# A change to a kernel

A Trainium2 kernel in raw Bass. Each change is traced through the code before it is run; then its result is given, and at the end why.

## The inputs

From the reference program:

~~~python
D_MODEL = 1024
BATCH = 1
SEQ = 256
DEPTH = 1
SC_WIDTH = D_MODEL
CONV_K = 3
GMLP_WIDTH = D_MODEL
GMLP_GROUPS = 8
GMLP_GROUP_DIM = GMLP_WIDTH // GMLP_GROUPS
CHUNK = 128
N_EXPERTS = 32
TOP_K = 4
D_FF = D_MODEL
SWIGLU_LIMIT = 7.0
SWIGLU_ALPHA = 1.702
MOE_BLOCK = 256
NORM_EPS = 1e-6
D_IN = 3 * SC_WIDTH + 2 * GMLP_WIDTH + 2 * D_MODEL
kernel_name = "hybrid_conv_gmlp_moe_adaln_trunk"
_drawn_inputs = setup_inputs
def setup_inputs(seed: int = 0) -> dict:
    key = jax.random.key(seed)
    ks = jax.random.split(key, 19)
    def nrm(k, shape, std):
        return jax.random.normal(k, shape, jnp.float32) * std
    return {
        "x": nrm(ks[0], (BATCH, SEQ, D_MODEL), 1.0),
        "c": nrm(ks[1], (BATCH, D_MODEL), 1.0),
        "w_ada": nrm(ks[2], (DEPTH, D_MODEL, 6 * D_MODEL), 0.5 * D_MODEL ** -0.5),
        "b_ada": nrm(ks[3], (DEPTH, 6 * D_MODEL), 0.1),
        "norm_mix_g": 1.0 + nrm(ks[4], (DEPTH, D_MODEL), 0.05),
        "w_in": nrm(ks[5], (DEPTH, D_MODEL, D_IN), D_MODEL ** -0.5),
        "conv_w": nrm(ks[6], (DEPTH, CONV_K, SC_WIDTH), CONV_K ** -0.5),
        "w_spatial": nrm(ks[7], (DEPTH, GMLP_GROUPS, CHUNK, CHUNK), CHUNK ** -0.5),
        "b_spatial": 1.0 + nrm(ks[8], (DEPTH, GMLP_GROUPS, CHUNK), 0.1),
        "ln_v_g": 1.0 + nrm(ks[9], (DEPTH, GMLP_WIDTH), 0.05),
        "w_out": nrm(ks[10], (DEPTH, D_MODEL, D_MODEL), D_MODEL ** -0.5),
        "norm_ffn_g": 1.0 + nrm(ks[11], (DEPTH, D_MODEL), 0.05),
        "router_w": nrm(ks[12], (DEPTH, D_MODEL, N_EXPERTS), D_MODEL ** -0.5),
        "router_b": nrm(ks[13], (DEPTH, N_EXPERTS), 0.01),
        "w_gate_up": nrm(ks[14], (DEPTH, N_EXPERTS, D_MODEL, 2 * D_FF), D_MODEL ** -0.5),
        "b_gate_up": nrm(ks[15], (DEPTH, N_EXPERTS, 2 * D_FF), 0.02),
        "w_down": nrm(ks[16], (DEPTH, N_EXPERTS, D_FF, D_MODEL), D_FF ** -0.5),
        "b_down": nrm(ks[17], (DEPTH, N_EXPERTS, D_MODEL), 0.02),
        "final_norm_g": 1.0 + nrm(ks[18], (D_MODEL,), 0.05),
    }
def setup_inputs(seed=0):
    import zlib
    import numpy as np
    out = dict(_drawn_inputs(seed))
    spreads = {}
    factors = {'b_spatial': 3.601, 'ln_v_g': 6.097, 'router_b': 11.754, 'b_gate_up': 8.0, 'b_down': 8.0}
    for name, (base, spread) in spreads.items():
        noise = np.random.default_rng([zlib.crc32(name.encode()), seed]).standard_normal(out[name].shape)
        drawn = base * np.exp(spread * noise) if base else spread * noise
        out[name] = __import__('jax').numpy.asarray(drawn.astype(out[name].dtype))
    for name, factor in factors.items():
        out[name] = (out[name] * factor).astype(out[name].dtype)
    return out
~~~

## The kernel

This version passes the check below. Parts that the changes do not touch are left out, as marked.

~~~python
import concourse.bass as bass
from concourse import mybir
from contextlib import ExitStack
def hybrid_trunk(nc, x_in, c_in, w_ada, b_ada, norm_mix_g, w_in, conv_w, w_spatial, b_spatial, ln_v_g,
                 w_out, norm_ffn_g, router_w, router_b, w_gate_up, b_gate_up, w_down, b_down,
                 final_norm_g, out):
    f32r = mybir.dt.float32r
    f32, i32, u32, bf16 = mybir.dt.float32, mybir.dt.int32, mybir.dt.uint32, mybir.dt.bfloat16
    ALU, ACT, AX = mybir.AluOpType, mybir.ActivationFunctionType, mybir.AxisListType
    ds = bass.ds
    P = 128
    DEPTH, D, D_IN = w_in.shape
    T = x_in.shape[1]
    E = router_w.shape[2]
    FF = w_down.shape[2]
    NG = w_spatial.shape[1]
    TOP_K = 4
    LIMIT, ALPHA, EPS = 7.0, 1.702, 1e-6
    TA = T // P
    KT = D // P
    HALF = 512
    NH = D // HALF
    CAP = 32
    MAXR = T // CAP
    NQ = P // CAP
    QC = D // NQ
# ... lines 27 to 29 left out
    QW = HALF // P
    assert DEPTH == 1 and T == 2 * P and D == 2 * HALF and FF == D and NG == KT and E == 32
    SC_X, SC_B, SC_C, U_, V_, GATE_A, GATE_B = range(7)
# ... lines 33 to 37 left out
    SPLITS = 2
# ... lines 39 to 45 left out
    split_units = [n for n, u in enumerate(units) if u[0] != "ada"]
# ... lines 47 to 50 left out
    with ctx:
        def sb(name, shape, dt=f32):
            return ctx.enter_context(nc.sbuf_tensor(name, shape, dt))
        def sem(name):
            return ctx.enter_context(nc.semaphore(name))
# ... lines 56 to 69 left out
        hT = sb("hT", [P, KT, T])
        mT = sb("mT", [P, KT, T])
        x_sb = sb("x_sb", [P, TA, D])
        HV = sb("HV", [P, TA, D])
        mod = sb("mod", [P, 3, HALF])
        EW = sb("EW", [P, 3 * HALF])
        b_gu = sb("b_gu", [P, HALF])
        ident = sb("ident", [P, P])
        iota = sb("iota", [P, CAP])
        pos = sb("pos", [P, TA, E])
        wts = sb("wts", [P, TA, E])
        cols = sb("cols", [P, 5 * KT])
        stat = sb("stat", [P, 64])
# ... lines 83 to 85 left out
        accA = tmp[:, 0:D].rearrange("p (t n) -> p t n", n=T)
        accB = tmp[:, D:2 * D].rearrange("p (t n) -> p t n", n=T)
        accC = tmp[:, 2 * D:3 * D].rearrange("p (t n) -> p t n", n=T)
        ws_nat = tmp[:, 0:D].rearrange("p (g s) -> p g s", g=NG)
        bs_all = tmp[:, 3 * D:4 * D].rearrange("p (g t) -> p g t", g=NG)
# ... lines 91 to 98 stand in the diff
        rb = late[:, 7 * P + E:7 * P + 2 * E]
        cT = late[:, 7 * P + 2 * E:7 * P + 2 * E + KT]
        shm = late[:, 7 * P + 2 * E + KT:7 * P + 2 * E + 2 * KT]
        scm = late[:, 7 * P + 2 * E + 2 * KT:7 * P + 2 * E + 3 * KT]
        sig = late[:, 8 * P:8 * P + HALF]
        stmp = late[:, 8 * P + HALF:8 * P + 2 * HALF]
        junk = [tmp[:, D:2 * D], tmp[:, 2 * D:3 * D]]
# ... lines 106 to 123 stand in the diff
            return slot(n, 2).rearrange("p (k n) -> p k n", k=KT)[:, rows_, :]
        PAIRS = SLOTS // 2
        GATE, UP, DOWN = range(3)
        TURN = PAIRS
# ... lines 128 to 134 left out
        S = work[:, 0:256].rearrange("p (a s) -> p a s", a=TA)
        Sw = work[:, 256:512].rearrange("p (a s) -> p a s", a=TA)
        SwT = work[:, 512:512 + T]
        hg = work[:, 768:768 + QC]
        hTg = work[:, 1024:1024 + QC].rearrange("p (q s) -> p q s", q=KQ)
        actT = work[:, 1280:1280 + QC].rearrange("p (q s) -> p q s", q=KQ)
        wts4 = work[:, 1280:1280 + TA * P].rearrange("p (a n) -> p a n", a=TA)
        sel = work[:, 1536:1536 + P].rearrange("p (j s) -> p j s", j=4)
        work2 = hT[:, :, :].rearrange("p k t -> p (k t)")
        yw = work2[:, 0:QC]
        yr = work2[:, QC:2 * QC]
        yp = work2[:, 2 * QC:2 * QC + PARTS * QC // 2].bitcast(bf16).rearrange("p (m n) -> p m n", m=PARTS)
        ST = work2[:, 4 * QC:4 * QC + T // 2].bitcast(bf16)
        gs, sg, ua = EW[:, 0:QC], EW[:, HALF:HALF + QC], EW[:, 2 * HALF:2 * HALF + QC]
        gfin = slot(block_slot(3 * (E - 2) + UP))[:, 0:D]
# ... lines 150 to 155 stand in the diff
        s_slot = [sem(f"s_slot{n}") for n in range(RING)]
        ada_used = sem("ada_used"); split_h = sem("split_h"); split_l = sem("split_l")
        c_ident = sem("c_ident"); c_iota = sem("c_iota"); c_late = sem("c_late"); pool_step = sem("pool_step")
        ws_masked = sem("ws_masked")
        dve_step = sem("dve_step")
        act_step = sem("act_step")
# ... lines 162 to 170 left out
        sec_act = sem("sec_act")
        sec_dve = sem("sec_dve")
        sp_done = sem("sp_done"); sp_used = sem("sp_used"); m_sum = sem("m_sum"); mh_ready = sem("mh_ready"); m_ready = sem("m_ready")
        hh_ready = sem("hh_ready"); hl_ready = sem("hl_ready")
# ... lines 175 to 181 stand in the diff
        wT_ready = sem("wT_ready"); table_ready = sem("table_ready"); y_zero = sem("y_zero"); pos_moved = sem("pos_moved"); over_ready = sem("over_ready")
        y_open = sem("y_open"); dn_zero = sem("dn_zero"); yw_ready = sem("yw_ready"); st_ready = sem("st_ready"); y_cut = sem("y_cut"); y_rest = sem("y_rest")
        s_block = [[sem(f"s_block{r}{q}") for q in range(4)] for r in range(PAIRS)]
        s_ready = sem("s_ready"); sw_ready = sem("sw_ready"); sel_ready = sem("sel_ready")
        gathered = sem("gathered"); hg_ready = sem("hg_ready"); hTg_done = sem("hTg_done")
# ... lines 187 to 196 left out
        out_v = w_out[0].rearrange("(k p) n -> p k n", p=P)
        gu_v = w_gate_up[0].rearrange("e (q k p) n -> e q p k n", k=2, p=P)
        dn_v = w_down[0].rearrange("e (q k p) n -> e q p k n", k=2, p=P)
        SS, VAR, STD, RST = 0, 4, 6, 8
# ... lines 201 to 206 stand in the diff
            return dve_order.index((h, s, b)) + 1
        act_order = [(h, s, b) for h in range(NH) for s in SECTIONS if s in (SC_C, GATE_A, U_, GATE_B) for b in range(2)]
        def act_bank(h, s, b):
            return act_order.index((h, s, b)) + 1
# ... lines 211 to 219 left out
        def part_of(t, c):
            k = KT // SPLITS
# ... lines 222 to 224 left out
        def _(sp):
            sp.dma_start(rows[4 * KT:5 * KT, :], c_in[0].rearrange("(k p) -> k p", p=P)).then_inc(s_rows, 16)
            sp.dma_start(rows[0:KT, :], norm_mix_g[0].rearrange("(k p) -> k p", p=P)).then_inc(s_rows, 16)
            sp.dma_start(rows[KT:4 * KT, :], conv_w[0].rearrange("j (k p) -> (j k) p", p=P)).then_inc(s_rows, 16)
            sp.dma_start(x_sb[:, :, :], x_in[0].rearrange("(a p) n -> p a n", p=P)).then_inc(s_x, 16)
            for n, (kind, s, h) in enumerate(units):
                if n >= RING:
                    m = n - RING
                    if m in ada_units:
                        sp.wait_ge(ada_used, ada_units.index(m) + 1)
                    else:
                        sp.wait_ge(split_l, SPLITS * (split_units.index(m) + 1))
# ... lines 237 to 243 left out
                if n == split_units[0]:
                    k = KT // SPLITS
                    sp.dma_start(dst[:, 0:k, :], src[:, 0:k, :]).then_inc(s_first, 16)
                    sp.dma_start(dst[:, k:KT, :], src[:, k:KT, :]).then_inc(s_slot[n % RING], 16)
                else:
                    sp.dma_start(dst, src).then_inc(s_slot[n % RING], 16)
                if n == split_units[1]:
                    sp.dma_start(ws_nat, w_spatial[0].rearrange("g t s -> t g s")).then_inc(s_ws, 16)
                    sp.dma_start(bs_all, b_spatial[0].partition_broadcast(P)).then_inc(s_bs, 16)
                    sp.dma_start(lng, ln_v_g[0].partition_broadcast(P)).then_inc(s_lng, 16)
                if n == split_units[3]:
                    for j in range(4):
                        sp.dma_start(mod[32 * j:32 * j + 32, 1:3, :], ba[j][1:3].partition_broadcast(32)).then_inc(s_bada_rest, 16)
                if n == split_units[5]:
                    gf = norm_ffn_g[0].rearrange("(j n) -> j n", j=NH)
                    for j in range(NH):
                        sp.dma_start(gffn[32 * j:32 * j + 32, :], gf[j].partition_broadcast(32)).then_inc(s_gffn, 16)
                    sp.dma_start(rw, router_w[0].rearrange("(k p) e -> p k e", p=P)).then_inc(s_rw, 16)
                    sp.dma_start(rb, router_b[0].partition_broadcast(P)).then_inc(s_rw, 16)
                    sp.dma_start(b_gu[:, :], b_gate_up[0].rearrange("e (j n) -> (e j) n", j=4)).then_inc(s_bgu, 16)
                    sp.wait_ge(cols_ready, 1)
                    sp.dma_start(b_dn[0:E, :], b_down[0]).then_inc(s_bdn, 16)
            def load(b, e, qs=range(4)):
                src = (gu_v[e, :, :, :, 0:FF], gu_v[e, :, :, :, FF:2 * FF], dn_v[e, :, :, :, :])[b % 3]
# ... lines 268 to 278 stand in the diff
            load(2, 0, (2, 3))
            load(3, 1, (0, 1))
            sp.wait_ge(mix_done, TA * NH)
            load(3, 1, (2, 3))
            load(4, 1)
            sp.wait_ge(table_ready, 1)
            load(1, 0, (3,))
            with sp.Fori(0, TURNS) as i:
                for b in range(PAIRS, PAIRS + 3 * TURN):
                    sp.wait_ge(released, 3 * TURN * i + b - PAIRS + 1)
                    load(b, TURN * i + b // 3)
            b = 3 * E - 1
            sp.wait_ge(released, b - PAIRS + 1)
            load(b, E - 1)
            sp.wait_ge(released, 3 * (E - 2) + UP + 1)
            sp.dma_start(gfin, final_norm_g[:].partition_broadcast(P)).then_inc(s_gfin, 16)
            for a in range(TA):
                sp.wait_ge(o_ready, NH * (a + 1))
                sp.dma_start(out[0, a * P:(a + 1) * P, :], x_sb[:, a, :]).then_inc(s_out, 16)
            sp.wait_ge(s_out, 16 * TA)
# ... lines 299 to 336 left out
        def _(act):
            A = nc.scalar.activation
            for j in range(4):
                act.dma_start(mod[32 * j:32 * j + 32, 0, :], ba[j][0].partition_broadcast(32)).then_inc(s_bada, 16)
            act.wait_ge(s_x, 16)
            for a in range(TA):
                A(junk[a], x_sb[:, a, :], ACT.Square, accum_out=stat[:, SS + a:SS + a + 1]).then_inc(x_sq, 1)
            act.wait_ge(x_var, 1)
            A(stat[:, STD:STD + TA], stat[:, VAR:VAR + TA], ACT.Sqrt).then_inc(x_std, 1)
            act.wait_ge(cols_ready, 1)
            A(cT, cols[:, 4 * KT:5 * KT], ACT.Silu).then_inc(silu_done, 1)
            def split_high(j, cs=range(SPLITS)):
                n = split_units[j]
                src = raw_slot(n).rearrange("p (k n) -> p k n", k=KT)
                for c in cs:
# ... lines 352 to 357 left out
                    A(part_of(wh[j % 2], c), part_of(src, c), ACT.Copy).then_inc(split_h, 1)
# ... lines 359 to 361 left out
            for k in range(KT // 2, KT):
                A(hf[:, k, :], B[k // 2][:, T * (k % 2):T * (k % 2) + T], ACT.Identity,
                  scale=scm[:, k:k + 1], bias=shm[:, k:k + 1]).then_inc(hT_act, 1)
            act.wait_ge(hT_dve, KT // 2)
            A(part_of(hh, 0), part_of(hf, 0), ACT.Copy).then_inc(hh_ready, 1)
            act.wait_ge(hT_act, KT // 2)
            A(part_of(hh, 1), part_of(hf, 1), ACT.Copy).then_inc(hh_ready, 1)
            split_high(0, (1,))
            split_high(1)
            for h in range(NH):
                split_high(2 + h)
                for a in range(TA):
                    act.wait_ge(v_done, NH * h + a + 1)
                    A(HV[:, a, h * HALF:(h + 1) * HALF], B[4 + 2 * h + a][:, :], ACT.Gelu,
                      accum_out=stat[:, VS + 2 * a + h:VS + 2 * a + h + 1]).then_inc(v_gelu, 1)
            act.wait_ge(v_mu, 1)
            for a in range(TA):
                A(junk[a], HV[:, a, :], ACT.Square, bias=stat[:, NMU + a:NMU + a + 1],
                  accum_out=stat[:, VSS + a:VSS + a + 1]).then_inc(v_sq, 1)
            act.wait_ge(v_var, 1)
            A(stat[:, VSTD:VSTD + TA], stat[:, VVAR:VVAR + TA], ACT.Sqrt).then_inc(v_std, 1)
            def m_high(h, b):
                act.wait_ge(m_sum, 2 * h + b + 1)
                A(mh[:, 4 * h + 2 * b:4 * h + 2 * b + 2, :], accB[:, 2 * b:2 * b + 2, :], ACT.Copy).then_inc(mh_ready, 1)
            for h in range(NH):
                for n, s in enumerate(SECTIONS):
                    for b in range(2):
# ... lines 389 to 397 left out
                        if s == SC_C:
# ... lines 399 to 402 left out
                            A(accA[:, 2 * b:2 * b + 2, :], bank.rearrange("p (t n) -> p t n", n=T), ACT.Copy).then_inc(sec_act, 1)
                        elif s == U_:
                            if h > 0:
                                act.wait_ge(m_sum, 2 * (h - 1) + b + 1)
                            A(accC[:, 2 * b:2 * b + 2, :], bank.rearrange("p (t n) -> p t n", n=T), ACT.Gelu).then_inc(sec_act, 1)
                        else:
# ... lines 409 to 412 left out
                            if s == GATE_B:
                                act.wait_ge(sec_dve, dve_bank(h, GATE_A, 1) if b == 0 else dve_bank(h, GATE_B, 0))
                            A(sig, bank, ACT.Sigmoid).then_inc(sec_act, 1)
                m_high(h, 1)
# ... lines 417 to 442 stand in the diff
                n = act.snap(rnd, min_val=0, max_val=ALL_ROUNDS)
                act.wait_ge(gmin_ready, n + 1)
                A(sg, gs, ACT.Sigmoid, scale=ALPHA).then_inc(sig_ready, 1)
                if not last:
                    act.wait_ge(gathered, n + 2)
                    A(hg, Db[:, 0:QC], ACT.Copy).then_inc(hg_ready, 1)
                act.wait_ge(actT_done, n + 1)
                A(actT, Xb[:, 0:QC].rearrange("p (q s) -> p q s", q=KQ), ACT.Copy).then_inc(actT_ready, 1)
                act.wait_ge(swT_done, n + 1)
                A(SwT, Ub[:, 0:T], ACT.Copy, accum_out=stat[:, WSL:WSL + 1]).then_inc(swT_ready, 1)
                act.wait_ge(down_done, n + 1)
                act.wait_ge(swT_ready, n + 2)
                A(yw, Db[:, 0:QC], ACT.Copy, scale=stat[:, WSL:WSL + 1]).then_inc(yw_ready, 1)
                act.reg_add(rnd, rnd, 1)
            def expert(e, last=False):
                more = act.value_load(rounds[0:1, ds(e, 1)], min_val=0, max_val=MAXR - 1)
# ... lines 459 to 462 left out
            act.wait_ge(table_ready, 1)
# ... lines 464 to 468 left out
            for h in range(NH):
                act.wait_ge(gf_done, h + 1)
                A(HV[:, 0, h * HALF:(h + 1) * HALF], B[4 + h][:, :], ACT.Copy).then_inc(gf_sb, 1)
            for n in range(TA * NH):
                act.wait_ge(x3_ready, n + 1)
                a, h = n // NH, n % NH
                A(EW[:, HALF * (n % 2):HALF * (n % 2) + HALF], x_sb[:, a, h * HALF:(h + 1) * HALF], ACT.Square,
                  accum_out=stat[:, SS3 + 2 * a + h:SS3 + 2 * a + h + 1]).then_inc(x3_sq, 1)
                act.wait_ge(x3_sq, n + 1)
                if n % NH == NH - 1:
                    act.wait_ge(x3_var, a + 1)
                    A(stat[:, STD3 + a:STD3 + a + 1], stat[:, VAR3 + a:VAR3 + a + 1], ACT.Sqrt).then_inc(x3_std, 1)
        @block.vector
        def _(dve):
            V = nc.vector
            steps = [0]
            def step(ins):
                steps[0] += 1
                ins.then_inc(dve_step, 1)
                dve.wait_ge(dve_step, steps[0])
            dve.wait_ge(x_sq, TA)
            V.tensor_scalar(stat[:, VAR:VAR + TA], stat[:, SS:SS + TA], 1.0 / D, EPS, ALU.mult, ALU.add).then_inc(x_var, 1)
            dve.wait_ge(x_std, 1)
            step(V.reciprocal(stat[:, RST:RST + TA], stat[:, STD:STD + TA]))
            for a in range(TA):
                V.tensor_scalar(HV[:, a, :], x_sb[:, a, :], stat[:, RST + a:RST + a + 1], None, ALU.mult).then_inc(xn_ready, 1)
# ... lines 495 to 497 left out
            V.tensor_copy(cond, cT.unsqueeze(2).broadcast_to([P, KT, 32])).then_inc(cond_ready, 1)
            def add_bias(i):
# ... lines 500 to 504 left out
                V.tensor_tensor(mod[:, i, :], B[7][:, :], mod[:, i, :], ALU.add).then_inc(mod_ready, 1)
# ... lines 506 to 510 left out
            V.scalar_tensor_tensor(scm.rearrange("p (j q) -> p j q", j=NH), mt[:, 2:4, :, 0], 1.0,
                                   cols[:, 0:KT].rearrange("p (j q) -> p j q", j=NH), ALU.add, ALU.mult).then_inc(scale_ready, 1)
# ... lines 513 to 534 left out
            V.tensor_scalar(stat[:, NMU:NMU + TA], stat[:, NMU:NMU + TA], -1.0 / D, None, ALU.mult).then_inc(v_mu, 1)
            dve.wait_ge(v_sq, TA)
            V.tensor_scalar(stat[:, VVAR:VVAR + TA], stat[:, VSS:VSS + TA], 1.0 / D, EPS, ALU.mult, ALU.add).then_inc(v_var, 1)
# ... lines 538 to 540 left out
            for a in range(TA):
                step(V.tensor_scalar(HV[:, a, :], HV[:, a, :], stat[:, NMU + a:NMU + a + 1],
                                     stat[:, VRST + a:VRST + a + 1], ALU.add, ALU.mult))
                V.tensor_tensor(HV[:, a, :], HV[:, a, :], lng, ALU.mult).then_inc(v_ready, 1)
# ... lines 545 to 551 left out
            for h in range(NH):
                for n, s in enumerate(SECTIONS):
                    for b in range(2):
# ... lines 555 to 561 left out
                        if s == SC_X:
# ... lines 563 to 566 left out
                            V.tensor_tensor(accA[:, two, :], accA[:, two, :], bank, ALU.mult).then_inc(sec_dve, 1)
# ... lines 568 to 574 left out
                        elif s == SC_B:
                            dve.wait_ge(sec_done, m + 1)
                            V.tensor_tensor(accB[:, two, :], accB[:, two, :], bank, ALU.mult).then_inc(sec_dve, 1)
                            dve.wait_ge(sec_dve, dve_bank(h, s, b))
                        elif s == GATE_A:
                            dve.wait_ge(sec_act, act_bank(h, s, b))
                            V.tensor_tensor(accB[:, two, :], accB[:, two, :], tiles(sig), ALU.mult).then_inc(sec_dve, 1)
                        elif s == U_:
                            c = 2 * h + b
                            dve.wait_ge(sp_done, c + 1)
                            bias = bs_all[:, 4 * h + 2 * b:4 * h + 2 * b + 2, :].unsqueeze(2).broadcast_to([P, 2, TA, P])
                            V.tensor_tensor(stmp.rearrange("p (t a n) -> p t a n", t=2, a=TA),
                                            B[6][:, :].rearrange("p (t a n) -> p t a n", t=2, a=TA), bias, ALU.add).then_inc(sp_used, 1)
                            dve.wait_ge(sp_used, c + 1)
                            dve.wait_ge(sec_act, act_bank(h, s, b))
                            step(V.tensor_tensor(accC[:, two, :], accC[:, two, :], tiles(stmp), ALU.mult))
                        elif s == GATE_B:
                            dve.wait_ge(sec_act, act_bank(h, s, b))
                            V.tensor_tensor(accC[:, two, :], accC[:, two, :], tiles(sig), ALU.mult).then_inc(sec_dve, 1)
                            dve.wait_ge(sec_dve, dve_bank(h, s, b))
                            V.tensor_tensor(accB[:, two, :], accB[:, two, :], accC[:, two, :], ALU.add).then_inc(m_sum, 1)
                    if s == U_:
# ... lines 597 to 637 stand in the diff
            for a in range(TA):
                step(V.max_index(topi[:, a, :], top[:, a, :], logits[:, a, :]))
            step(V.tensor_copy(topf, topi))
            oh = onehot.rearrange("p (a j) e -> p a j e", a=TA)
            for a in range(TA):
# ... lines 643 to 663 stand in the diff
                                    pos[:, a, ds(e, 1)], None, ALU.is_equal).then_inc(s_ready, 1)
            def select_weighted(e):
                for a in range(TA):
                    V.tensor_scalar(Sw[:, a, :].rearrange("p (g s) -> p g s", g=NQ), iota[:, :].unsqueeze(1).broadcast_to([P, NQ, CAP]),
                                    pos[:, a, ds(e, 1)], wts[:, a, ds(e, 1)], ALU.is_equal, ALU.mult).then_inc(sw_ready, 1)
            def select_bias(e):
                V.tensor_copy(sel, ident[:, ds(4 * e, 4)].unsqueeze(2).broadcast_to([P, 4, CAP])).then_inc(sel_ready, 1)
# ... lines 671 to 677 stand in the diff
            select_weighted(0)
            select_bias(0)
            dve.wait_ge(hTg_done, 1)
            V.tensor_copy(hTg, G[:, 0:QC].rearrange("p (q s) -> p q s", q=KQ)).then_inc(hTg_ready, 1)
            rnd = dve.alloc_register("dve_round")
            dve.reg_mov(rnd, 0)
            dve.wait_ge(table_ready, 1)
            def one_round(e, follower, last=False):
                n = dve.snap(rnd, min_val=0, max_val=ALL_ROUNDS)
                if not last:
                    dve.wait_ge(sw_ready, TA * n + TA)
                    V.tensor_scalar(pos[:, :, ds(e, 1)], pos[:, :, ds(e, 1)], -float(CAP), None, ALU.add).then_inc(pos_moved, 1)
                    dve.wait_ge(gathered, n + 1)
# ... lines 691 to 693 left out
                V.tensor_scalar(gs, G[:, 0:QC], LIMIT, None, ALU.min).then_inc(gmin_ready, 1)
                dve.wait_ge(sig_ready, n + 1)
                V.tensor_tensor(gs, gs, sg, ALU.mult).then_inc(gs_ready, 1)
                dve.wait_ge(up_done, n + 1)
                V.tensor_scalar(ua, Ub[:, 0:QC], LIMIT, -LIMIT, ALU.min, ALU.max).then_inc(clip_done, 1)
                dve.wait_ge(gs_ready, n + 1)
                dve.wait_ge(clip_done, n + 1)
                V.scalar_tensor_tensor(ua, ua, 1.0, gs, ALU.add, ALU.mult).then_inc(act_ready, 1)
                if not last:
                    dve.wait_ge(hTg_done, n + 2)
                    V.tensor_copy(hTg, G[:, 0:QC].rearrange("p (q s) -> p q s", q=KQ)).then_inc(hTg_ready, 1)
# ... lines 705 to 731 left out
            for a in range(TA):
                for g in range(NQ):
                    cs = slice(g * QC, (g + 1) * QC)
                    dve.wait_ge(gf_sb, NH if a else g * QC // HALF + 1)
                    step(V.tensor_tensor(HV[:, 1, cs], Yb[g][:, a * QC:(a + 1) * QC], HV[:, 0, cs], ALU.mult))
                    ins = V.tensor_tensor(x_sb[:, a, cs], x_sb[:, a, cs], HV[:, 1, cs], ALU.add)
# ... lines 738 to 742 left out
            for a in range(TA):
# ... lines 744 to 750 left out
                for h in range(NH):
                    cs = slice(h * HALF, (h + 1) * HALF)
# ... lines 753 to 755 left out
        def _(pe):
            M = nc.tensor.matmul
            TR = nc.tensor.transpose
            def arrived(n):
                pe.wait_ge(s_slot[n % RING], 16 * (n // RING + 1))
            def split_ready(j, k):
                if k % (KT // SPLITS) == 0:
                    pe.wait_ge(split_l, SPLITS * j + k // (KT // SPLITS) + 1)
# ... lines 764 to 769 left out
            TR(B[6][:, 0:5 * KT], rows, ident[0:5 * KT, 0:5 * KT]).then_inc(rowsT_done, 1)
# ... lines 771 to 797 left out
            for h in range(NH):
                if h == 0:
                    pe.wait_ge(scale_ready, 1)
                for c in range(SPLITS):
                    if h == 0:
                        pe.wait_ge(hl_ready, c + 1)
                    for a in range(TA):
# ... lines 805 to 808 left out
                        if c == SPLITS - 1:
                            t.then_inc(v_done, 1)
            pe.wait_ge(ws_masked, 1)
            for g in range(NG):
                t = TR(B[2 + g // 4][:, P * (g % 4):P * (g % 4) + P], ws_nat[:, g, :], ident[:, :])
            t.then_inc(wsT_done, 1)
            def spatial(c):
                if c == 0:
                    pe.wait_ge(v_ready, TA)
                    pe.wait_ge(v_gelu, TA * NH)
                else:
                    pe.wait_ge(sp_used, c)
                for g in (2 * c, 2 * c + 1):
                    for a in range(TA):
                        o = T * (g % 2) + P * a
                        t = M(B[6][:, o:o + P], HV[:, a, g * P:(g + 1) * P], wsT[:, g, :], start=True, stop=True)
                t.then_inc(sp_done, 1)
            for h in range(NH):
# ... lines 827 to 834 stand in the diff
                        if m >= 4 and m < 6:
                            pe.wait_ge(v_gelu, m - 3)
                        if m >= 6:
                            m0 = m - 6
# ... lines 839 to 843 left out
                        for tt in range(2):
                            for k in range(KT):
                                split_ready(j, k)
                                cs = slice(P * (2 * b + tt), P * (2 * b + tt) + P)
# ... lines 848 to 857 stand in the diff
            for h in range(NH):
                j = NH + NS * NH + h
                for ks in (range(0, KT - 2), range(KT - 2, KT)):
                    for a in range(TA):
                        for k in ks:
                            if h + a == 0 and k % 2 == 0:
                                pe.wait_ge(m_ready, k // 2 + 1)
                            split_ready(j, k)
                            ts = slice(a * P, (a + 1) * P)
                            t = product(B[TA * h + a][:, :], k, (mh[:, k, ts], ml[:, k, ts]), (wh[j % 2][:, k, :], wl[j % 2][:, k, :]))
                        if ks[-1] == KT - 1:
# ... lines 869 to 910 stand in the diff
                        t = M(Db[CAP * g:CAP * g + CAP, 0:QC], S[:, a, CAP * g:CAP * g + CAP], HV[:, a, g * QC:(g + 1) * QC],
                              start=(a == 0), stop=(a == TA - 1))
                t.then_inc(gathered, 1)
            def turn(dst, src, signal):
                for q in range(KQ):
                    t = TR(dst[:, P * q:P * q + P], src[:, P * q:P * q + P], ident[:, :])
                t.then_inc(signal, 1)
            def open_sum(g):
# ... lines 919 to 940 stand in the diff
            pe.reg_mov(rnd, 0)
            def stream(dst, src, b, uses, first):
                for k in range(KT):
                    if k % 2 == 0:
                        pe.wait_ge(s_block[b % PAIRS][k // 2], 16 * uses)
                    for g in range(NQ):
                        t = M(dst[CAP * g:CAP * g + CAP, 0:QC], src[:, k % KQ, CAP * (k // KQ):CAP * (k // KQ) + CAP],
                              w_half(block_slot(b), k)[:, g * QC:(g + 1) * QC], start=(first and k == 0), stop=(k == KT - 1))
                return t
            def bias(dst, j0):
                ts = [M(dst[CAP * g:CAP * g + CAP, 0:QC], sel[:, j0 + g // 2, :], b_gu[:, QC * (g % 2):QC * (g % 2) + QC],
                        start=True, stop=False) for g in range(NQ)]
                return ts[0]
            def scatter():
                for a in range(TA):
                    for m in range(PARTS):
                        for g in range(NQ):
                            rows_ = slice(CAP * g, CAP * g + CAP)
# ... lines 959 to 961 left out
            def one_round(e, b, turns, done, last=False):
# ... lines 963 to 967 left out
                stream(G, hTg, b + GATE, uses[GATE], False).then_inc(gate_done, 1)
# ... lines 969 to 973 left out
                if not last:
                    pe.wait_ge(yw_ready, n + 1)
                    pe.wait_ge(s_ready, TA * n + 2 * TA)
# ... lines 977 to 984 left out
                if not last:
                    pe.wait_ge(hg_ready, n + 2)
# ... lines 987 to 992 left out
                stream(Db, actT, b + DOWN, uses[DOWN], True).then_inc(down_done, 1)
# ... lines 994 to 1034 left out
~~~

## The check

Each version is built for the chip and then run in the instruction-level simulator with its race detector on. The run must end, and the outputs must be finite and agree with the reference within bounds. A version can fail by a data race, a semaphore race, a deadlock, NaN or inf, wrong values, a read of memory that it has not written, or a refusal by the build. The simulator fills memory that was never written with NaN and refuses most reads of bytes that still belong to an earlier tile.

## Change 1, to the kernel above

~~~diff
--- before.py
+++ after.py
@@ -91,8 +91,8 @@
         wsT = tmp[:, 4 * D:5 * D].rearrange("p (g t) -> p g t", g=NG)
         lng = tmp[:, 5 * D:6 * D]
         late = tmp[:, 6 * D:8 * D]
-        below = late[:, 0:P]
-        ones = late[:, P:2 * P]
+        below = late[:, 0:P // 2].bitcast(bf16)
+        ones = late[:, P:P + P // 2].bitcast(bf16)
         rw = late[:, 3 * P:3 * P + KT * E].rearrange("p (k e) -> p k e", k=KT)
         cond = late[:, 5 * P:5 * P + KT * 32].rearrange("p (k r) -> p k r", k=KT)
         stack = late[:, 7 * P:7 * P + E]
@@ -106,18 +106,21 @@
         hf = tmp[:, D:3 * D].rearrange("p (k t) -> p k t", t=T)
         rows = EW[0:5 * KT, HALF:HALF + P]
         gffn = EW[0:64, 2 * HALF:3 * HALF]
+        gffn_all = EW[:, 2 * HALF:3 * HALF]
+        gate = [sig, stmp]
         b_dn = EW[:, 0:2 * HALF]
         part = EW[:, 2 * HALF:2 * HALF + T]
         wT = EW[:, 2 * HALF + T:2 * HALF + 2 * T]
         onehot = mod[:, 0, 0:8 * E].rearrange("p (n e) -> p n e", e=E)
         logits = mod[:, 0, 8 * E:10 * E].rearrange("p (a e) -> p a e", a=TA)
-        mask = mod[:, 0, 10 * E:12 * E].rearrange("p (a e) -> p a e", a=TA)
+        mask = mod[:, 0, 10 * E:11 * E].bitcast(bf16).rearrange("p (a e) -> p a e", a=TA)
         top = mod[:, 0, 12 * E:12 * E + 16].rearrange("p (a j) -> p a j", a=TA)
         topi = mod[:, 0, 12 * E + 16:12 * E + 32].bitcast(u32).rearrange("p (a j) -> p a j", a=TA)
         topf = mod[:, 0, 12 * E + 32:12 * E + 48].rearrange("p (a j) -> p a j", a=TA)
         topw = mod[:, 0, 12 * E + 48:12 * E + 56].rearrange("p (a j) -> p a j", a=TA)
         negm = mod[:, 0, 12 * E + 56:12 * E + 58]
         esum = mod[:, 0, 12 * E + 58:12 * E + 60]
+        shl = mod[:, 0, 12 * E + 64:13 * E + 64]
         over = mod[0:1, 0, 0:E * (MAXR - 1)].rearrange("p (e m) -> p e m", e=E)
         nover = mod[0:1, 0, E * (MAXR - 1):E * MAXR]
         def w_half(n, rows_):
@@ -150,6 +153,7 @@
         B = [ctx.enter_context(nc.psum_tensor(f"B{n}", [P, HALF], f32)) for n in range(8)]
         Yb = B[0:NQ]
         G, Ub, Db, Xb = B[4], B[5], B[6], B[7]
+        ranks = B[4][:, 0:3 * E]
         s_x = sem("s_x"); s_rows = sem("s_rows"); s_bada = sem("s_bada"); s_bada_rest = sem("s_bada_rest"); s_first = sem("s_first"); s_gffn = sem("s_gffn")
         s_ws = sem("s_ws"); s_bs = sem("s_bs"); s_lng = sem("s_lng"); s_rw = sem("s_rw")
         s_bgu = sem("s_bgu"); s_bdn = sem("s_bdn"); s_gfin = sem("s_gfin"); s_out = sem("s_out")
@@ -175,7 +179,7 @@
         mix_done = sem("mix_done"); gm_done = sem("gm_done"); gm_sb = sem("gm_sb")
         x2_ready = sem("x2_ready"); xs_ready = sem("xs_ready"); x2_sq = sem("x2_sq"); x2_var = sem("x2_var"); x2_std = sem("x2_std")
         fs_row = sem("fs_row"); fs_done = sem("fs_done"); fh_done = sem("fh_done")
-        h2_ready = sem("h2_ready"); h2T_done = sem("h2T_done"); h2T_act = sem("h2T_act"); h2T_dve = sem("h2T_dve")
+        fhT_done = sem("fhT_done"); fhT_ready = sem("fhT_ready"); shl_done = sem("shl_done"); shl_ready = sem("shl_ready"); h2_ready = sem("h2_ready"); h2T_done = sem("h2T_done"); h2T_act = sem("h2T_act"); h2T_dve = sem("h2T_dve")
         part_done = sem("part_done"); part_ready = sem("part_ready"); lg_done = sem("lg_done")
         top_ready = sem("top_ready"); exp_done = sem("exp_done"); mask_ready = sem("mask_ready")
         wts_ready = sem("wts_ready"); rank_done = sem("rank_done"); wT_done = sem("wT_done")
@@ -201,6 +205,7 @@
         VS, NMU, VSS, VVAR, VSTD, VRST = 10, 14, 16, 18, 20, 22
         SS2, VAR2, STD2, RST2 = 24, 30, 32, 34
         SS3, VAR3, STD3, RST3 = 36, 42, 44, 46
+        WARM = 49
         WSL = 48
         dve_order = [(h, s, b) for h in range(NH) for s in SECTIONS if s not in (SC_C, U_) for b in range(2)]
         def dve_bank(h, s, b):
@@ -268,11 +273,14 @@
                 for q in qs:
                     sp.dma_start(w_half(block_slot(b), slice(2 * q, 2 * q + 2)), src[q]).then_inc(s_block[b % PAIRS][q], 16)
             assert [n % RING for n in (NU - 3, NU - 2, NU - 1)] == [1, 2, 0]
+            sp.wait_ge(split_l, SPLITS * (len(split_units) - 2))
+            load(0, 0, (2, 3))
+            sp.wait_ge(sp_done, NG // 2)
+            load(1, 0, (2,))
             sp.wait_ge(split_l, SPLITS * (len(split_units) - 1))
-            load(0, 0, (2, 3))
             load(2, 0, (0, 1))
             sp.wait_ge(m_ready, NH * 2)
-            load(1, 0, (0, 1, 2))
+            load(1, 0, (0, 1))
             sp.wait_ge(split_l, SPLITS * len(split_units))
             load(0, 0, (0, 1))
             sp.wait_ge(mix_done, TA)
@@ -417,26 +425,32 @@
             split_high(len(split_units) - 1)
             for h in range(NH):
                 act.wait_ge(gm_done, h + 1)
-                A(HV[:, 0, h * HALF:(h + 1) * HALF], B[4 + h][:, :], ACT.Copy).then_inc(gm_sb, 1)
+                A(gate[h], B[4 + h][:, :], ACT.Copy).then_inc(gm_sb, 1)
+            A(stat[:, WARM:WARM + 1], stat[:, VVAR:VVAR + 1], ACT.Sqrt).then_inc(act_step, 1)
             for n in range(TA * NH):
                 act.wait_ge(x2_ready, n + 1)
                 a, h = n % TA, n // TA
-                A(sig if n % 2 else stmp, x_sb[:, a, h * HALF:(h + 1) * HALF], ACT.Square,
+                A(gffn_all, x_sb[:, a, h * HALF:(h + 1) * HALF], ACT.Square,
                   accum_out=stat[:, SS2 + 2 * a + h:SS2 + 2 * a + h + 1]).then_inc(x2_sq, 1)
                 act.wait_ge(x2_sq, n + 1)
+                if n == TA - 1:
+                    for a2 in range(TA):
+                        act.wait_ge(h2T_done, a2 + 1)
+                        A(hT[:, 0:QW, a2 * P:(a2 + 1) * P], B[a2][:, :].rearrange("p (k t) -> p k t", t=P), ACT.Copy).then_inc(h2T_act, 1)
             act.wait_ge(x2_var, 1)
             A(stat[:, STD2:STD2 + TA], stat[:, VAR2:VAR2 + TA], ACT.Sqrt).then_inc(x2_std, 1)
-            act.wait_ge(h2T_done, 2)
-            for b in (2, 3):
-                A(hT[:, 2 * b:2 * b + 2, :], B[b][:, :].rearrange("p (k t) -> p k t", t=T), ACT.Copy).then_inc(h2T_act, 1)
+            act.wait_ge(h2T_done, 4)
+            A(hT[:, QW:KT, P:T], B[3][:, :].rearrange("p (k t) -> p k t", t=P), ACT.Copy).then_inc(h2T_act, 1)
+            act.wait_ge(part_done, 1)
+            A(part, B[6][:, 0:T], ACT.Copy).then_inc(part_ready, 1)
             act.wait_ge(top_ready, 1)
             for a in range(TA):
                 A(topw[:, a, :], top[:, a, 0:TOP_K], ACT.Exp, bias=negm[:, a:a + 1],
                   accum_out=esum[:, a:a + 1]).then_inc(exp_done, 1)
+            act.wait_ge(gathered, 1)
+            A(hg, Db[:, 0:QC], ACT.Copy).then_inc(hg_ready, 1)
             act.wait_ge(wT_done, 1)
             A(wT, B[7][:, 0:T], ACT.Copy).then_inc(wT_ready, 1)
-            act.wait_ge(gathered, 1)
-            A(hg, Db[:, 0:QC], ACT.Copy).then_inc(hg_ready, 1)
             rnd = act.alloc_register("act_round")
             act.reg_mov(rnd, 0)
             def one_round(last=False):
@@ -597,41 +611,45 @@
                         add_bias(1 + h)
                 m_low(h, 1)
             split_low(len(split_units) - 1)
+            dve.wait_ge(fhT_done, 1)
+            st_ = B[6][:, :].rearrange("p (q j r) -> p j q r", q=QW, j=4)
+            V.tensor_copy(shm.rearrange("p (j q) -> p j q", j=NH), st_[:, 2:4, :, 0]).then_inc(fhT_ready, 1)
             dve.wait_ge(s_gffn, 16 * NH)
             dve.wait_ge(mod_ready, 3)
             V.scalar_tensor_tensor(mod[0:64, 2, :], mod[0:64, 2, :], 1.0, gffn, ALU.add, ALU.mult).then_inc(fs_row, 1)
+            dve.wait_ge(fs_row, 1)
             for n in range(TA * NH):
                 a, h = n % TA, n // TA
                 cs = slice(h * HALF, (h + 1) * HALF)
                 dve.wait_ge(mix_done, n + 1)
                 dve.wait_ge(gm_sb, h + 1)
-                step(V.tensor_tensor(HV[:, 1, cs], B[n][:, :], HV[:, 0, cs], ALU.mult))
-                V.tensor_tensor(x_sb[:, a, cs], x_sb[:, a, cs], HV[:, 1, cs], ALU.add).then_inc(x2_ready, 1)
+                step(V.tensor_tensor(HV[:, a, cs], B[n][:, :], gate[h], ALU.mult))
+                V.tensor_tensor(x_sb[:, a, cs], x_sb[:, a, cs], HV[:, a, cs], ALU.add).then_inc(x2_ready, 1)
                 dve.wait_ge(x2_ready, n + 1)
-                if a == TA - 1:
-                    dve.wait_ge(fs_done, h + 1)
-                    for a2 in range(TA):
-                        V.tensor_tensor(HV[:, a2, cs], x_sb[:, a2, cs], B[6 + h][:, :], ALU.mult).then_inc(xs_ready, 1)
+                dve.wait_ge(fs_done, h + 1)
+                V.tensor_tensor(HV[:, a, cs], x_sb[:, a, cs], B[6 + h][:, :], ALU.mult).then_inc(xs_ready, 1)
+                if n == TA - 1:
+                    dve.wait_ge(shl_done, 1)
+                    V.tensor_tensor(shl, B[6][:, T + TA * E:T + TA * E + E], rb, ALU.add).then_inc(shl_ready, 1)
             dve.wait_ge(x2_sq, TA * NH)
             step(V.tensor_tensor(stat[:, VAR2:VAR2 + TA], stat[:, SS2:SS2 + 4:2], stat[:, SS2 + 1:SS2 + 4:2], ALU.add))
             V.tensor_scalar(stat[:, VAR2:VAR2 + TA], stat[:, VAR2:VAR2 + TA], 1.0 / D, EPS, ALU.mult, ALU.add).then_inc(x2_var, 1)
+            dve.wait_ge(h2T_done, 3)
+            V.tensor_copy(hT[:, QW:KT, 0:P], B[2][:, :].rearrange("p (k t) -> p k t", t=P)).then_inc(h2T_dve, 1)
             dve.wait_ge(x2_std, 1)
             step(V.reciprocal(stat[:, RST2:RST2 + TA], stat[:, STD2:STD2 + TA]))
-            for h in range(NH):
+            def h_norm(h, a):
                 cs = slice(h * HALF, (h + 1) * HALF)
                 dve.wait_ge(fh_done, h + 1)
-                for a in range(TA):
-                    dve.wait_ge(xs_ready, TA * h + a + 1)
-                    V.scalar_tensor_tensor(HV[:, a, cs], HV[:, a, cs], stat[:, RST2 + a:RST2 + a + 1], B[4 + h][:, :], ALU.mult, ALU.add).then_inc(h2_ready, 1)
-            dve.wait_ge(h2T_done, 1)
-            for b in (0, 1):
-                V.tensor_copy(hT[:, 2 * b:2 * b + 2, :], B[b][:, :].rearrange("p (k t) -> p k t", t=T)).then_inc(h2T_dve, 1)
-            dve.wait_ge(part_done, 1)
-            V.tensor_copy(part, B[4][:, 0:T]).then_inc(part_ready, 1)
+                V.scalar_tensor_tensor(HV[:, a, cs], HV[:, a, cs], stat[:, RST2 + a:RST2 + a + 1], B[4 + h][:, :], ALU.mult, ALU.add).then_inc(h2_ready, 1)
+            h_norm(0, 0)
+            h_norm(0, 1)
+            h_norm(1, 0)
+            dve.wait_ge(shl_ready, 1)
             dve.wait_ge(lg_done, 1)
-            dve.wait_ge(s_rw, 32)
-            step(V.tensor_tensor(logits, B[5][:, 0:TA * E].rearrange("p (a e) -> p a e", a=TA),
-                                 rb.unsqueeze(1).broadcast_to([P, TA, E]), ALU.add))
+            for a in range(TA):
+                step(V.scalar_tensor_tensor(logits[:, a, :], B[6][:, T + a * E:T + (a + 1) * E], stat[:, RST2 + a:RST2 + a + 1],
+                                            shl, ALU.mult, ALU.add))
             for a in range(TA):
                 step(V.max(top[:, a, :], logits[:, a, :]))
             V.tensor_scalar(negm, top[:, :, 0], -1.0, None, ALU.mult).then_inc(top_ready, 1)
@@ -643,21 +661,17 @@
                 step(V.tensor_tensor(oh[:, a], iota[:, 0:E].unsqueeze(1).broadcast_to([P, TOP_K, E]),
                                      topf[:, a, 0:TOP_K].unsqueeze(2).broadcast_to([P, TOP_K, E]), ALU.is_equal))
             for a in range(TA):
-                V.tensor_reduce(mask[:, a, :], oh[:, a].rearrange("p j e -> p e j"), AX.X, ALU.add).then_inc(mask_ready, 1)
+                V.tensor_reduce(mask[:, a, :], oh[:, a].rearrange("p j e -> p e j"), AX.X, ALU.max).then_inc(mask_ready, 1)
+            h_norm(1, 1)
             dve.wait_ge(exp_done, TA)
             dve.wait_ge(mask_ready, TA)
             step(V.reciprocal(esum, esum))
             step(V.tensor_tensor(topw, topw, esum.unsqueeze(2).broadcast_to([P, TA, TOP_K]), ALU.mult))
             for a in range(TA):
                 step(V.tensor_tensor(oh[:, a], oh[:, a], topw[:, a, :].unsqueeze(2).broadcast_to([P, TOP_K, E]), ALU.mult))
-            for a in range(TA):
-                V.tensor_reduce(wts[:, a, :], oh[:, a].rearrange("p j e -> p e j"), AX.X, ALU.add).then_inc(wts_ready, 1)
-            dve.wait_ge(wts_ready, TA)
-            V.tensor_copy(wts4.rearrange("p a (r e) -> p a r e", e=E), wts[:, :, :].unsqueeze(2).broadcast_to([P, TA, P // E, E])).then_inc(wts_ready, 1)
             dve.wait_ge(rank_done, 1)
-            step(V.scalar_tensor_tensor(pos[:, :, :], B[6][:, 0:TA * E].rearrange("p (a e) -> p a e", a=TA), 1.0, mask, ALU.add, ALU.mult))
+            step(V.scalar_tensor_tensor(pos[:, :, :], ranks[:, 0:TA * E].rearrange("p (a e) -> p a e", a=TA), 1.0, mask, ALU.add, ALU.mult))
             step(V.tensor_scalar(pos[:, :, :], pos[:, :, :], -1.0, None, ALU.add))
-            dve.wait_ge(wts_ready, TA)
             def select(e):
                 for a in range(TA):
                     V.tensor_scalar(S[:, a, :].rearrange("p (g s) -> p g s", g=NQ), iota[:, :].unsqueeze(1).broadcast_to([P, NQ, CAP]),
@@ -671,7 +685,11 @@
             dve.wait_ge(c_iota, 1)
             dve.wait_ge(c_ident, 1)
             select(0)
-            step(V.scalar_tensor_tensor(over, B[6][0:1, TA * E:TA * E + E].unsqueeze(2).broadcast_to([1, E, MAXR - 1]), 1.0 / CAP,
+            for a in range(TA):
+                V.tensor_reduce(wts[:, a, :], oh[:, a].rearrange("p j e -> p e j"), AX.X, ALU.add).then_inc(wts_ready, 1)
+            dve.wait_ge(wts_ready, TA)
+            V.tensor_copy(wts4.rearrange("p a (r e) -> p a r e", e=E), wts[:, :, :].unsqueeze(2).broadcast_to([P, TA, P // E, E])).then_inc(wts_ready, 1)
+            step(V.scalar_tensor_tensor(over, ranks[0:1, TA * E:TA * E + E].unsqueeze(2).broadcast_to([1, E, MAXR - 1]), 1.0 / CAP,
                                         iota[0:1, 1:MAXR].unsqueeze(1).broadcast_to([1, E, MAXR - 1]), ALU.mult, ALU.is_gt))
             step(V.tensor_reduce(nover, over, AX.X, ALU.add))
             V.tensor_copy(rounds[:, :], nover).then_inc(table_ready, 1)
@@ -827,8 +845,8 @@
                 for i, s in enumerate(SECTIONS):
                     j = NH + NS * h + i
                     for b in range(2):
-                        if s == U_:
-                            spatial(2 * h + b)
+                        if s == U_ and b == 0:
+                            spatial(2 * h)
                         m = 2 * (NS * h + i) + b
                         if m == 2:
                             pe.wait_ge(wsT_ready, 2)
@@ -848,10 +866,22 @@
                                 t = product(B[m % 6][:, T * tt:T * tt + T], k, (wh[j % 2][:, k, cs], wl[j % 2][:, k, cs]),
                                             (hh[:, k, :], hl[:, k, :]))
                         t.then_inc(sec_done, 1)
+                    if s == U_:
+                        spatial(2 * h + 1)
                     if i < 4:
                         modulation(1 + h, i)
             def spread(dst, i, j, signal):
                 M(dst[:, :], ident[:, 32 * j:32 * j + 1].broadcast_to([P, P]), mod[:, i, :], start=True, stop=True).then_inc(signal, 1)
+            def turn_x(h, a):
+                for q in range(QW):
+                    k = QW * h + q
+                    t = TR(B[TA * h + a][:, P * q:P * q + P], HV[:, a, k * P:(k + 1) * P], ident[:, :])
+                t.then_inc(h2T_done, 1)
+            def route(ks):
+                for k in ks:
+                    j = k % 4
+                    t = M(B[6][32 * j:32 * j + 32, 0:T], rw[:, k, :], hT[:, k, :], start=(k < 4), stop=(k >= 4))
+                return t
             pe.wait_ge(c_late, 1)
             pe.wait_ge(mod_ready, 2)
             pe.wait_ge(sec_act, act_bank(NH - 1, GATE_A, 1))
@@ -869,42 +899,49 @@
                             t.then_inc(mix_done, 1)
                     if h == 0 and ks[0] == 0:
                         pe.wait_ge(sec_act, act_bank(NH - 1, GATE_B, 1))
-                        pe.wait_ge(sp_used, NG // 2)
                         for i in range(NH):
                             spread(B[4 + i], 1, i, gm_done)
+                        pe.wait_ge(sp_used, NG // 2)
+                        for q in range(QW):
+                            t = TR(B[6][:, P * q:P * q + P], mod[:, 1, P * q:P * q + P], ident[:, :])
+                        t.then_inc(fhT_done, 1)
+                    if h == NH - 1 and ks[0] == 0:
+                        pe.wait_ge(xs_ready, TA)
+                        for a in range(TA):
+                            turn_x(0, a)
+                        pe.wait_ge(s_rw, 32)
+                        for k in range(KT):
+                            t = M(B[6][:, T + TA * E:T + TA * E + E], shm[:, k:k + 1].broadcast_to([P, P]), rw[:, k, :],
+                                  start=(k == 0), stop=(k == KT - 1))
+                        t.then_inc(shl_done, 1)
                 if h == 0:
                     pe.wait_ge(fs_row, 1)
+                    pe.wait_ge(fhT_ready, 1)
                     for i in range(NH):
                         spread(B[6 + i], 2, i, fs_done)
                     pe.wait_ge(gm_sb, NH)
                     for i in range(NH):
                         spread(B[4 + i], 1, 2 + i, fh_done)
-            pe.wait_ge(x2_ready, TA * NH)
-            for k in range(KT):
-                pe.wait_ge(h2_ready, TA if k < KT // 2 else TA * NH)
-                for a in range(TA):
-                    c = T * (k % 2) + P * a
-                    t = TR(B[k // 2][:, c:c + P], HV[:, a, k * P:(k + 1) * P], ident[:, :])
-                if k % 4 == 3:
-                    t.then_inc(h2T_done, 1)
-            pe.wait_ge(s_rw, 32)
-            pe.wait_ge(h2T_dve, 2)
-            for k in range(KT):
-                if k == 4:
-                    pe.wait_ge(h2T_act, 2)
-                j = k % 4
-                t = M(B[4][32 * j:32 * j + 32, 0:T], rw[:, k, :], hT[:, k, :], start=(k < 4), stop=(k >= 4))
-            t.then_inc(part_done, 1)
+            pe.wait_ge(h2T_act, 2)
+            pe.wait_ge(shl_ready, 1)
+            route(range(0, 4))
+            for a in range(TA):
+                pe.wait_ge(xs_ready, TA + a + 1)
+                turn_x(1, a)
+            pe.wait_ge(h2T_dve, 1)
+            pe.wait_ge(h2T_act, 3)
+            route(range(4, 8)).then_inc(part_done, 1)
             pe.wait_ge(part_ready, 1)
             for a in range(TA):
-                t = M(B[5][:, a * E:(a + 1) * E], part[:, a * P:(a + 1) * P], stack, start=True, stop=True)
+                t = M(B[6][:, T + a * E:T + (a + 1) * E], part[:, a * P:(a + 1) * P], stack, start=True, stop=True)
             t.then_inc(lg_done, 1)
             pe.wait_ge(mask_ready, TA)
-            M(B[6][:, 0:E], below, mask[:, 0, :], start=True, stop=True)
-            M(B[6][:, E:2 * E], below, mask[:, 1, :], start=True, stop=False)
-            M(B[6][:, E:2 * E], ones, mask[:, 0, :], start=False, stop=True)
-            M(B[6][:, 2 * E:3 * E], ones, mask[:, 0, :], start=True, stop=False)
-            M(B[6][:, 2 * E:3 * E], ones, mask[:, 1, :], start=False, stop=True).then_inc(rank_done, 1)
+            pe.wait_ge(h2_ready, TA)
+            M(ranks[:, 0:E], below, mask[:, 0, :], start=True, stop=True)
+            M(ranks[:, E:2 * E], below, mask[:, 1, :], start=True, stop=False)
+            M(ranks[:, E:2 * E], ones, mask[:, 0, :], start=False, stop=True)
+            M(ranks[:, 2 * E:3 * E], ones, mask[:, 0, :], start=True, stop=False)
+            M(ranks[:, 2 * E:3 * E], ones, mask[:, 1, :], start=False, stop=True).then_inc(rank_done, 1)
             def gather():
                 for a in range(TA):
                     for g in range(NQ):
@@ -919,22 +956,21 @@
                 for a in range(TA):
                     M(Yb[g][:, a * QC:(a + 1) * QC], wT[:, a * P:(a + 1) * P], b_dn[:, g * QC:(g + 1) * QC],
                       start=(a == 0), stop=True, skip_group_check=True)
+            pe.wait_ge(s_ready, TA)
+            pe.wait_ge(h2_ready, TA * NH)
+            gather()
             pe.wait_ge(wts_ready, TA + 1)
             for a in range(TA):
                 t = TR(B[7][:, a * P:(a + 1) * P], wts4[:, a, :], ident[:, :])
             t.then_inc(wT_done, 1)
+            pe.wait_ge(hg_ready, 1)
+            pe.wait_ge(table_ready, 1)
+            turn(G, hg, hTg_done)
             pe.wait_ge(wT_ready, 1)
             pe.wait_ge(s_bdn, 16)
             pe.wait_ge(dn_zero, 1)
-            open_sum(0)
-            open_sum(1)
-            pe.wait_ge(table_ready, 1)
-            pe.wait_ge(s_ready, TA)
-            gather()
-            open_sum(2)
-            pe.wait_ge(hg_ready, 1)
-            turn(G, hg, hTg_done)
-            open_sum(3)
+            for g in range(NQ):
+                open_sum(g)
             pe.wait_ge(y_zero, 2)
             pe.wait_ge(s_bgu, 16)
             rnd = pe.alloc_register("pe_round")
~~~

### Trace

1. Hunks, in order.
- `below`, `ones` become bf16 views of `late`.
- New names: `gffn_all`, `gate=[sig,stmp]`, bf16 `mask`, `shl` (mod[:,0,448:480]), `ranks` (B4), `WARM`=49, and semaphores fhT_*/shl_*.
- SP: block 0 quarters 2,3 load after split_l of len-2 units. Block 1 quarter 2 loads after `sp_done`=4.
- ACT: gates go to sig/stmp, a warm Sqrt is added, squares go to gffn_all, hT copies come earlier, the part copy moves here, hg comes before wT.
- DVE: shm is rewritten, xs is made per n, shl is added, h_norm is split, logits use rstd, the wts reduces move after select.
- PE: odd spatial calls come after U_, x is transposed unnormalised, route splits in two, ranks move to B4, gather comes earlier.

2. Algebra. Old logits were (xs*rstd+shift)@rw+rb. Now hT holds transposed xs and `shl` = shift@rw+rb. The TR puts mod[32j+r,1,128q+p] at B6[p,128q+32j+r]. `st_[:, 2:4, :, 0]` takes j=2,3, so shm[:,4j'+q] is shift chunk k=4j'+q. Those are the rows `spread(B[4 + i], 1, 2 + i, fh_done)` uses for the shift. The product with `rw[:, k, :]` over eight k gives the same row in every partition. The values agree up to rounding.

3. Spatial order. For h=0, spatial(0) runs, then U b=0, U b=1, then spatial(1) with `sp_used`≥1. DVE at U b=0 needs sp_done 1 and sec_act, both reachable. At b=1 it needs sp_done 2, which PE issues after products that need only banks released six sections earlier. For h=1, spatial(2) waits sp_used 2 and spatial(3) waits 3. No cycle appears.

4. SP loads. Does block 1 quarter 2 hit live bytes? The block 1 address is in omitted lines. The old order (q3 after table_ready) fits block 1 lying on `tmp`, with q2 = tmp[4D:6D] = wsT, lng. The last wsT reads end at sp_done 4. The lng reads end before v_ready, which spatial(0) waited on. Block 0 q2,3 fits ring slot 1, unit NU-3. If that is the third-last split unit, split_l at 2*(len-2) releases it; the unit list is omitted. Every unit DMA was already issued, so these waits block no split.

5. Gates. `A(gate[h], ...)` overwrites sig and stmp. `m_high(1,1)` waits m_sum 4. DVE increments that only after `dve.wait_ge(sec_dve, dve_bank(h, s, b))` on the last sig read, and stmp's read was a `step`. Both are free.

6. Bank 6. PE waits sp_used 4, then transposes. DVE copies shm after fhT_done, and PE waits fhT_ready before spreading fs into B6. Then xs_ready 2 means both B6 readers (n=0,1) are done, since n=2,3 read B7. shl goes to columns 320:352, DVE reads it, and `pe.wait_ge(shl_ready, 1)` precedes route. Route k=0..3 starts one group in each of four quadrants. Only B2/B3 are written before k=4..7 accumulate. By the Trainium skill's PSUM page, bits clear per bank and quadrant, so nothing disturbs these groups. The lg matmuls at 256:320 follow part_ready, when columns 0:256 have been read.

7. Mix loop, n=0..3. n=0: HV[:,0,0:512]=B0*sig, step; x_sb is added; x2_ready 1 is waited; HV is overwritten by x*B6; xs_ready 1. n=1 is alike, then it waits shl_done. PE reaches shl after mix h=1 k=0..5, with xs_ready 2, needing nothing later from DVE. n=2 waits mix_done 3, which PE gives after shl. ACT at n=1 waits h2T_done 2, also behind xs_ready 2 only. n=3 reads B3. No circular wait. HV's earlier readers, the spatial matmuls, ended at the sp_done 4 that DVE waited on.

8. turn_x(0,a) writes B0/B1 after xs_ready 2, past the DVE reads. turn_x(1,a) writes B2+a after xs_ready 3+a. hT is written while mix k=6,7 still reads mh/ml. Could those lie in hT? Their definitions are omitted. No printed line places them in hT, so this stays a small unknown.

9. h_norm lost its xs_ready waits. Are its read and overwrite of HV ordered? DVE waits `h2T_done, 3`. PE issued that after xs_ready 3, and the TensorE page says matmuls complete in program order, so turn_x(0,0), (0,1) and (1,0) have read. This covers h_norm(0,0), (0,1) and (1,0). h_norm(1,1) follows lg_done, behind xs_ready 4 and turn_x(1,1). Both hazards are ordered for all four.

10. hT reads. Route 0..3 waits h2T_act 2. Route 4..7 waits h2T_dve 1 and h2T_act 3, covering columns 0:128 from DVE and 128:256 from ACT.

11. Squares into gffn_all. gffn was read by the fs_row instruction, and DVE waits fs_row before any x2_ready. ACT waits x2_sq each trip, so `part` over the same bytes is ordered. WARM reads VVAR, written long before; column 49 is free of STD3/RST3/WSL and below 64. `act_step` gets an increment; any waiter on it is unseen.

12. mod[:,0] map: onehot 0:256, logits 256:320, mask 320:352, top 384, topi 400, topf 416, topw 432, negm 440, esum 442:444, shl 448:480. They are disjoint. `over`/`nover` cover 0:256 of partition 0 and overwrite onehot after `dve.wait_ge(wts_ready, TA)`, so the delayed reduces have finished.

13. bf16. mask is reduced with max into bf16, so it is no low-precision sum, and 0/1 is exact. below/ones × mask are both bf16 and sum in fp32, exact. The DVE pos instruction has one PSUM input; so do logits and h_norm. The Pool fill of below/ones is omitted; it writes through those names.

14. ranks in B4. h_norm(0,*) are the first two h2_ready increments, and PE waits TA=2. `turn(G, ...)` reuses B4 after table_ready, which follows both the pos and over reads. mask_ready is waited before oh is scaled.

15. Gather writes B6 after s_ready 2, past the logits `step`, and h2_ready 4 covers HV. ACT then sees gathered 1 and copies hg. PE, without needing hg, waits wts_ready 3, transposes into B7 (last read at xs n=3), then waits hg_ready 1. ACT does wT after hg. No crossing. open_sum overwrites B0..B3 after the h2T_act 3 and h2T_dve 1 waits. Block 1 q3 over `late` loads after table_ready: rw, stack, shm, below, ones and rb are all finished by then.

16. Forecast. No fault was found in printed lines. The riskiest new access is h_norm overwriting HV with its xs_ready waits gone; `dve.wait_ge(h2T_done, 3)` and lg_done close it. The remaining risk sits in omitted definitions: mh/ml placement, the unit list, and any act_step waiter. The version is expected to pass.

Verdict before the run: it passes the check (chance of passing: 83 in 100).

### Result

The version passed the check.

## Why change 1 passed

A near version failed with a data race:

~~~text
PsumBankConflict: PSUM bank conflict (core 0): PE WRITE(B6) and the earlier DVE READ(B6) both use PSUM bank 6, partitions 0-31, and nothing orders them: the earlier instruction is DVE instruction #124 and engine PE is only synchronized with DVE instructions through #123.
Prior Instruction I-1515 : DVE TensorTensor wait:S[shl_done]>=1 out=[dt.float32@mod_set+448:[[1536, 128], [1, 32]]] in=[dt.float32@B6_set+320:[[512, 128], [1, 32]], dt.float32@tmp_set+7072:[[8192, 128], [1, 32]]] op=AluOpType.add  update:S[dve_step]++1
[cut]
~~~

From that version to this one (the hunks that bear on the fault; 7 others are left out):

~~~diff
--- before.py
+++ after.py
@@ -180,5 +180,5 @@
         x2_ready = sem("x2_ready"); xs_ready = sem("xs_ready"); x2_sq = sem("x2_sq"); x2_var = sem("x2_var"); x2_std = sem("x2_std")
         fs_row = sem("fs_row"); fs_done = sem("fs_done"); fh_done = sem("fh_done")
-        fhT_done = sem("fhT_done"); fhT_ready = sem("fhT_ready"); shl_done = sem("shl_done"); h2_ready = sem("h2_ready"); h2T_done = sem("h2T_done"); h2T_act = sem("h2T_act"); h2T_dve = sem("h2T_dve")
+        fhT_done = sem("fhT_done"); fhT_ready = sem("fhT_ready"); shl_done = sem("shl_done"); shl_ready = sem("shl_ready"); h2_ready = sem("h2_ready"); h2T_done = sem("h2T_done"); h2T_act = sem("h2T_act"); h2T_dve = sem("h2T_dve")
         part_done = sem("part_done"); part_ready = sem("part_ready"); lg_done = sem("lg_done")
         top_ready = sem("top_ready"); exp_done = sem("exp_done"); mask_ready = sem("mask_ready")
@@ -631,10 +631,10 @@
                 if n == TA - 1:
                     dve.wait_ge(shl_done, 1)
-                    step(V.tensor_tensor(shl, B[6][:, T + TA * E:T + TA * E + E], rb, ALU.add))
+                    V.tensor_tensor(shl, B[6][:, T + TA * E:T + TA * E + E], rb, ALU.add).then_inc(shl_ready, 1)
             dve.wait_ge(x2_sq, TA * NH)
             step(V.tensor_tensor(stat[:, VAR2:VAR2 + TA], stat[:, SS2:SS2 + 4:2], stat[:, SS2 + 1:SS2 + 4:2], ALU.add))
             V.tensor_scalar(stat[:, VAR2:VAR2 + TA], stat[:, VAR2:VAR2 + TA], 1.0 / D, EPS, ALU.mult, ALU.add).then_inc(x2_var, 1)
-            dve.wait_ge(h2T_done, 2)
-            V.tensor_copy(hT[:, 4:6, :], B[2][:, :].rearrange("p (k t) -> p k t", t=T)).then_inc(h2T_dve, 1)
+            dve.wait_ge(h2T_done, 3)
+            V.tensor_copy(hT[:, QW:KT, 0:P], B[2][:, :].rearrange("p (k t) -> p k t", t=P)).then_inc(h2T_dve, 1)
             dve.wait_ge(x2_std, 1)
             step(V.reciprocal(stat[:, RST2:RST2 + TA], stat[:, STD2:STD2 + TA]))
@@ -646,4 +646,5 @@
             h_norm(0, 1)
             h_norm(1, 0)
+            dve.wait_ge(shl_ready, 1)
             dve.wait_ge(lg_done, 1)
             for a in range(TA):
@@ -924,14 +924,12 @@
                         spread(B[4 + i], 1, 2 + i, fh_done)
             pe.wait_ge(h2T_act, 2)
-            pe.wait_ge(shl_done, 1)
+            pe.wait_ge(shl_ready, 1)
             route(range(0, 4))
             for a in range(TA):
                 pe.wait_ge(xs_ready, TA + a + 1)
-                t = turn_x(a, range(KT // 2, KT))
-            t.then_inc(h2T_done, 1)
+                turn_x(1, a)
             pe.wait_ge(h2T_dve, 1)
-            route((4, 5))
             pe.wait_ge(h2T_act, 3)
-            route((6, 7)).then_inc(part_done, 1)
+            route(range(4, 8)).then_inc(part_done, 1)
             pe.wait_ge(part_ready, 1)
             for a in range(TA):
~~~

The change packs B6 tightly. DVE reads the shift logits from `B[6][:, T + TA * E:T + TA * E + E]` (columns 320:352), then PE writes `route(range(0, 4))` into columns 0:256 of the same bank. No bytes overlap, but the Trainium skill's PSUM page says a TensorE write and a VectorE access in one bank and quadrant collide even at disjoint columns. The message applies the same bank rule.

The near version had PE wait on `shl_done`, PE's own increment, which says nothing of the DVE read. Its waits reach DVE only through `xs_ready` = 2. The message agrees: PE is synchronised through DVE #123, while I-1515, the `shl` add that waits on `shl_done`, is #124. The message prints no PE instruction; it is likely the first `route` matmul, the next PE write to B6.

Here the add itself carries `.then_inc(shl_ready, 1)` and PE runs `pe.wait_ge(shl_ready, 1)` before `route`. The `step` wait it replaces on DVE returns as `dve.wait_ge(shl_ready, 1)` before the logits read `shl`. Later B6 reuse is held by `part_ready` before the logit matmuls and by `s_ready` before `gather()`.

On a chip. No chip run of this version is shown, and a pass in the simulator leaves that open.

The trace in hindsight. The forecast was right. Step 6 decided it: it placed the `shl` read before `pe.wait_ge(shl_ready, 1)` and `route`, though step 16 ranked the HV overwrite as riskier. Step 3 is false in "banks released six sections earlier": `m0 = m - 6` counts half-section products, two per section, so it is three sections. Steps 4 and 15 guessed the addresses of block 1, and step 8 the placement of `mh`/`ml`. The pass shows no conflict there in this run, without showing the layout. The doubt about an unseen `act_step` waiter caused no failure either.

To carry over. When a change packs a small result into a PSUM bank and quadrant that PE writes again soon, check that PE is ordered after the other engine's read there, for example by a wait on an increment carried by that read or by a later compute instruction of that engine, and not merely by PE's own completion count, even where the columns are disjoint.
